# A change to a kernel

A Trainium2 kernel in Tile. Each change is traced through the code before it is run; then its result is given, and at the end why.

## The inputs

From the reference program:

~~~python
D_MODEL = 1024
BATCH = 1
SEQ = 1024
DEPTH = 1
MLA_HEADS = 8
MLA_Q_LORA = 256
MLA_KV_LORA = 128
MLA_NOPE = 64
MLA_ROPE = 32
MLA_V = 64
ROPE_THETA = 10000.0
Q_BLOCK = 128
GDN_HEADS = 4
GDN_DK = 128
GDN_DV = 128
GDN_CONV = 5
GDN_CHUNK = 64
D_FF = 4 * D_MODEL
EPS = 1e-6
MLA_WIDTH = MLA_HEADS * MLA_V
GDN_QK = GDN_HEADS * GDN_DK
GDN_WIDTH = GDN_HEADS * GDN_DV
GDN_QKV = 2 * GDN_QK + GDN_WIDTH
IN_SPLITS = (MLA_Q_LORA, MLA_KV_LORA, MLA_ROPE, GDN_QKV,
             GDN_HEADS, GDN_HEADS, GDN_HEADS, GDN_HEADS,
             GDN_WIDTH, D_MODEL, D_MODEL)
D_IN = (MLA_Q_LORA + MLA_KV_LORA + MLA_ROPE + GDN_QKV + 4 * GDN_HEADS
        + GDN_WIDTH + 2 * D_MODEL)
kernel_name = "hybrid_mla_gdn_gated_merge_encoder"
_drawn_inputs = setup_inputs
def setup_inputs(seed: int = 0) -> dict:
    key = jax.random.key(seed)
    ks = jax.random.split(key, 24)
    f32 = jnp.float32
    def nrm(k, shape, fan_in):
        return jax.random.normal(k, shape, f32) * (fan_in ** -0.5)
    def gain(k, shape):
        return 1.0 + 0.01 * jax.random.normal(k, shape, f32)
    x = jax.random.normal(ks[0], (BATCH, SEQ, D_MODEL), f32)
    offset = jax.random.randint(ks[1], (BATCH, 1), 0, 1024, dtype=jnp.int32)
    positions = (jnp.arange(SEQ, dtype=jnp.int32)[None, :] + offset).astype(jnp.int32)
    a_f = jax.random.uniform(ks[10], (DEPTH, GDN_HEADS), f32, 1.0, 16.0)
    a_b = jax.random.uniform(ks[11], (DEPTH, GDN_HEADS), f32, 1.0, 16.0)
    dt_f = jnp.exp(jax.random.uniform(ks[12], (DEPTH, GDN_HEADS), f32, math.log(1e-3), math.log(1e-1)))
    dt_b = jnp.exp(jax.random.uniform(ks[13], (DEPTH, GDN_HEADS), f32, math.log(1e-3), math.log(1e-1)))
    return {
        "x": x,
        "positions": positions,
        "norm1_w": gain(ks[2], (DEPTH, D_MODEL)),
        "w_in": nrm(ks[3], (DEPTH, D_MODEL, D_IN), D_MODEL),
        "q_norm_w": gain(ks[4], (DEPTH, MLA_Q_LORA)),
        "w_uq": nrm(ks[5], (DEPTH, MLA_Q_LORA, MLA_HEADS * (MLA_NOPE + MLA_ROPE)), MLA_Q_LORA),
        "kv_norm_w": gain(ks[6], (DEPTH, MLA_KV_LORA)),
        "w_ukv": nrm(ks[7], (DEPTH, MLA_KV_LORA, MLA_HEADS * (MLA_NOPE + MLA_V)), MLA_KV_LORA),
        "conv_w": nrm(ks[8], (DEPTH, GDN_CONV, GDN_QKV), GDN_CONV),
        "a_log_f": jnp.log(a_f),
        "dt_bias_f": dt_f + jnp.log(-jnp.expm1(-dt_f)),
        "a_log_b": jnp.log(a_b),
        "dt_bias_b": dt_b + jnp.log(-jnp.expm1(-dt_b)),
        "gdn_norm_w": gain(ks[9], (DEPTH, GDN_DV)),
        "w_proj_a": nrm(ks[14], (DEPTH, MLA_WIDTH, D_MODEL), MLA_WIDTH),
        "w_proj_b": nrm(ks[15], (DEPTH, GDN_WIDTH, D_MODEL), GDN_WIDTH),
        "w_out": nrm(ks[16], (DEPTH, D_MODEL, D_MODEL), D_MODEL),
        "norm2_w": gain(ks[17], (DEPTH, D_MODEL)),
        "w_ff1": nrm(ks[18], (DEPTH, D_MODEL, D_FF), D_MODEL),
        "w_ff2": nrm(ks[19], (DEPTH, D_FF, D_MODEL), D_FF),
        "final_norm_w": gain(ks[20], (D_MODEL,)),
    }
def setup_inputs(seed=0):
    import zlib
    import numpy as np
    out = dict(_drawn_inputs(seed))
    spreads = {}
    factors = {'norm1_w': 8.0,
     'q_norm_w': 29.255,
     'kv_norm_w': 32.392,
     'a_log_b': 4.549,
     'gdn_norm_w': 38.088,
     'norm2_w': 37.686,
     'final_norm_w': 35.236}
    for name, (base, spread) in spreads.items():
        noise = np.random.default_rng([zlib.crc32(name.encode()), seed]).standard_normal(out[name].shape)
        drawn = base * np.exp(spread * noise) if base else spread * noise
        out[name] = __import__('jax').numpy.asarray(drawn.astype(out[name].dtype))
    for name, factor in factors.items():
        out[name] = (out[name] * factor).astype(out[name].dtype)
    return out
~~~

## The kernel

This version passes the check below. Parts that the changes do not touch are left out, as marked.

~~~python
import math
from contextlib import ExitStack
import numpy as np
import concourse.bass as bass
import concourse.tile as tile
from concourse import mybir
from concourse._compat import with_exitstack
from concourse.masks import make_identity
F32 = mybir.dt.float32
F32R = mybir.dt.float32r
I32 = mybir.dt.int32
AF = mybir.ActivationFunctionType
ALU = mybir.AluOpType
AX = mybir.AxisListType
PSUM = bass.MemoryType.PSUM
DRAM = bass.MemoryType.DRAM
D = 1024
S = 1024
DFF = 4096
NH = 8
H = 4
C = 128
N = S // C
EPS = 1e-6
SCALE = 1.0 / math.sqrt(96.0)
GMIN = -120.0
MAGIC = 12582912.0
HALF = 512
ZAT = 8
NUNIT = 32
NFILL = 5
class Mem:
    def __init__(self, pool, tag, n):
        self.pool, self.tag, self.n = pool, tag, n
        self.live, self.k, self.peak = 0, 0, 0
    def alloc(self, r=False):
        self.live += 1
        self.k += 1
        self.peak = max(self.peak, self.live)
        assert self.live <= self.n, "no room"
        t = self.pool.tile([128, 1024], F32R if r else F32, tag=self.tag,
                           name=f"{self.tag}{self.k}", bufs=self.n)
        return Buf(self, t, r)
    def pair(self):
        return self.alloc(True), self.alloc(True)
class Buf:
    def __init__(self, mem, t, r):
        self.mem = mem
        self.r = t if r else None
        self.ap = t.bitcast(F32) if r else t
    def free(self):
        self.mem.live -= 1
def bc(ap, n):
    return ap.unsqueeze(2).to_broadcast([ap.shape[0], ap.shape[1], n])
def bcm(ap, n):
    return ap.unsqueeze(1).to_broadcast([ap.shape[0], n, ap.shape[1]])
@with_exitstack
def block_kernel(ctx: ExitStack, tc: tile.TileContext, xT, pos, cpar, gpar, w_in, w_uq, w_ukv,
                 w_proj, w_out, w_ff1, w_ff2, out, dbg=None):
    nc = tc.nc
    V, G, A, T = nc.vector, nc.gpsimd, nc.scalar, nc.tensor
    cp = ctx.enter_context(tc.tile_pool(name="cp", bufs=1))
    wp = ctx.enter_context(tc.tile_pool(name="wp", bufs=1))
    psA = ctx.enter_context(tc.tile_pool(name="psA", bufs=2, space=PSUM))
    psB = ctx.enter_context(tc.tile_pool(name="psB", bufs=4, space=PSUM))
    dr = ctx.enter_context(tc.tile_pool(name="dr", bufs=1, space=DRAM))
    def dump(name, ap):
        if dbg is not None and name in dbg:
            nc.sync.dma_start(dbg[name], ap)
    up = ctx.enter_context(tc.tile_pool(name="up", bufs=1))
    mem, fill = Mem(up, "u", NUNIT), Mem(up, "f", NFILL)
    bp = ctx.enter_context(tc.tile_pool(name="bp", bufs=1))
    sp = ctx.enter_context(tc.tile_pool(name="sp", bufs=1))
    def big(name):
        return bp.tile([128, 4096], F32, tag="b", name=name)
    def pa(name):
        return psA.tile([128, 1024], F32, tag="A", name=name)
    def pb(name):
        return psB.tile([128, 512], F32, tag="B", name=name)
    ident = cp.tile([128, 128], F32, name="ident")
    make_identity(nc, ident)
    ones = cp.tile([128, 128], F32, name="ones")
    V.memset(ones, 1.0)
    par = cp.tile([128, cpar.shape[1]], F32, name="par")
    nc.sync.dma_start(par, cpar)
    gp = cp.tile([64, 2], F32, name="gp")
    nc.sync.dma_start(gp, gpar)
    N1, N2, NF, QN, KVN, GN, CW, FREQ, PHI = 0, 8, 16, 24, 26, 27, 28, 88, 89
    def pcol(i):
        return par[:, i:i + 1]
    eps_t = cp.tile([128, 4], F32, name="eps_t")
    V.memset(eps_t[:, 0:1], EPS)
    V.memset(eps_t[:, 1:2], 128.0 * EPS * EPS)
    V.memset(eps_t[:, 2:3], 1.0)
    def wtile(src, name, eng=None):
        raw = wp.tile([128, 1024], F32, tag="wraw", name=f"{name}_r", bufs=3)
        nc.sync.dma_start(raw, src)
        hi = wp.tile([128, 1024], F32R, tag="whi", name=f"{name}_h", bufs=2)
        A.copy(hi, raw)
        lo = wp.tile([128, 1024], F32R, tag="wlo", name=f"{name}_l", bufs=2)
        (eng or V).tensor_tensor(lo, raw, hi.bitcast(F32), ALU.subtract)
        return hi, lo
    HS = [slice(0, HALF), slice(HALF, 2 * HALF)]
    def mm_pass(ps, w, x, start, stop):
        for sl in HS:
            T.matmul(ps[:, sl], w, x[:, sl], start=start, stop=stop)
    def mm3(ps, w, k0, xs):
        n = len(xs)
        for k, x in enumerate(xs):
            wk = w[0][:, (k0 + k) * 128:(k0 + k + 1) * 128]
            mm_pass(ps, wk, x[0].r, k == 0, False)
            mm_pass(ps, wk, x[1].r, False, False)
        for k, x in enumerate(xs):
            mm_pass(ps, w[1][:, (k0 + k) * 128:(k0 + k + 1) * 128], x[0].r, False, k == n - 1)
    def split(h, l, src, eng=V):
        A.copy(h.r, src)
        eng.tensor_tensor(l.r, src, h.ap, ALU.subtract)
    def sum_bc(tiles, name):
        ps = pa(name)
        for i, t in enumerate(tiles):
            for hf in range(2):
                T.matmul(ps[:, hf * HALF:(hf + 1) * HALF], ones, t[:, hf * HALF:(hf + 1) * HALF],
                         start=i == 0, stop=i == len(tiles) - 1)
        return ps
    nosync = mybir.DependencyInfo(mybir.DependencyClass.NoSync, mybir.DependencyReason.DATA)
    def rsqrt(dst, ps, scale, eps, m, t, after=None, eng=V):
        if after is not None:
            pre = A.preload_act_table_set("natural_log_exp_and_others")
            tc.add_manual_dep(pre.ins, after.ins.name, nosync, reason="table")
        ln = A.activation(dst, ps, AF.Ln, bias=eps, scale=scale)
        if after is not None:
            tc.add_manual_dep(ln.ins, pre.ins.name, nosync, reason="table")
        A.activation(dst, dst, AF.Exp, scale=-0.5)
        A.activation(t, dst, AF.Square)
        A.activation(m, ps, AF.Identity, bias=eps, scale=scale)
        eng.tensor_tensor(t, t, m, ALU.mult)
        eng.tensor_scalar(t, t, -0.5, 1.5, ALU.mult, ALU.add)
        eng.tensor_tensor(dst, dst, t, ALU.mult)
    cnt = [0]
    def half(name):
        cnt[0] += 1
        return sp.tile([128, 512], F32, tag="s", name=f"{name}{cnt[0]}", bufs=4)
    def rsqrt_bc(dst, ps, scale, eps, after=None, eng=V):
        for i, sl in enumerate(HS):
            rsqrt(dst.ap[:, sl], ps[:, sl], scale, eps, half("m"), half("t"),
                  None if i else after, eng)
    xt = []
    for k in range(8):
        xt.append(mem.alloc())
        nc.sync.dma_start(xt[k].ap, xT[k * 128:(k + 1) * 128, :])
    wz = [wtile(w_in[0], "wi0", G), wtile(w_in[1], "wi1", G)]
    psn = [pb("ps_n1a"), pb("ps_n1b")]
    acc = fill.alloc()
    for k in range(8):
        sq = acc if k == 0 else fill.alloc()
        last = A.activation(sq.ap, xt[k].ap, AF.Square)
        if 0 < k < 7:
            V.tensor_tensor(acc.ap, acc.ap, sq.ap, ALU.add)
            sq.free()
    for sl, ps in zip(HS, psn):
        T.matmul(ps, ones, acc.ap[:, sl], start=True, stop=False)
    for sl, ps in zip(HS, psn):
        T.matmul(ps, ones, sq.ap[:, sl], start=False, stop=True)
    acc.free()
    sq.free()
    r1 = fill.alloc()
    for i in range(2):
        rsqrt(r1.ap[:, HS[i]], psn[i], 1.0 / D, eps_t[:, 0:1], half("m"), half("t"),
              None if i else last)
    pz = [pa("ps_z0"), pa("ps_z1")]
    xs = []
    for k in range(8):
        x = xt[k].ap
        V.scalar_tensor_tensor(x, x, pcol(N1 + k), r1.ap, ALU.mult, ALU.mult)
        h, l = mem.pair()
        split(h, l, x, G if k % 2 else V)
        xt[k].free()
        xs.append((h, l))
        wk = slice(k * 128, (k + 1) * 128)
        for ps, w in zip(pz, wz):
            mm_pass(ps, w[0][:, wk], h.r, k == 0, False)
            mm_pass(ps, w[0][:, wk], l.r, False, False)
            mm_pass(ps, w[1][:, wk], h.r, False, k == 7)
    r1.free()
    wi = [0]
    def z_tile():
        i = wi[0]
        wi[0] += 1
        if i < 2:
            return pz[i]
        w = wtile(w_in[i], f"wi{i}", G)
        ps = pa(f"ps_z{i}")
        mm3(ps, w, 0, xs)
        return ps
    def conv_tile(dst, ch, slow=False):
        z = z_tile()
        if slow:
            zt = fill.alloc()
            A.copy(zt.ap, z)
            z = zt.ap
        c = CW + ch * 5
        A.activation(dst, z, AF.Copy, scale=pcol(c + 2))
        for t in (0, 1, 3, 4):
            o = t - 2
            d0, d1 = max(0, -o), S - max(0, o)
            V.scalar_tensor_tensor(dst[:, d0:d1], z[:, d0 + o:d1 + o], pcol(c + t),
                                   dst[:, d0:d1], ALU.mult, ALU.add)
        if slow:
            zt.free()
        A.activation(dst, dst, AF.Silu)
    kT = [mem.alloc() for _ in range(H)]
    kn = cp.tile([128, 32], F32, name="kn")
    d_ks = dr.tile([H, 128, 1024], F32, name="d_ks")
    d_vs = dr.tile([H, 128, 1024], F32, name="d_vs")
    def stack(src, h, dram):
        t = fill.alloc()
        for q in range(2):
            pst = pb(f"ps_st{h}_{q}")
            for n in range(4):
                o = (q * 4 + n) * C
                T.transpose(pst[:, n * C:(n + 1) * C], src.ap[:, o:o + C], ident)
            A.copy(t.ap[:, HS[q]], pst)
        A.dma_start(dram[h], t.ap)
        return t
    def k_tile(h, slow=False):
        conv_tile(kT[h].ap, 4 + h, slow)
        t = stack(kT[h], h, d_ks)
        for n in range(N):
            ins = A.activation(t.ap[:, n * C:(n + 1) * C], t.ap[:, n * C:(n + 1) * C], AF.Square,
                               accum_out=kn[:, h * N + n:h * N + n + 1])
        t.free()
        return ins
    for h in range(2):
        k_tile(h, True)
    ps = z_tile()
    zm = mem.alloc()
    A.copy(zm.ap, ps)
    d_misc = dr.tile([16, 1024], F32, name="d_misc")
    G.dma_start(d_misc, zm.ap[0:16, :])
    for h in range(2, H):
        last = k_tile(h)
    vl1, vl2 = mem.alloc(), mem.alloc()
    (i_gc, i_be, i_r, i_kd, i_cw, i_br, i_a, i_b, i_c, i_s0, i_s1, i_s2) = range(12)
    def L(i, p=slice(0, 64), c=slice(None)):
        t = vl1 if i < 8 else vl2
        return t.ap.rearrange("p (q c) -> p q c", q=8)[p, i % 8, c]
# ... lines 247 to 252 left out
    A.activation(tb, tb, AF.Exp, scale=-1.0)
# ... lines 254 to 263 left out
    sm = cp.tile([64, 4], F32, name="sm")
# ... lines 265 to 271 left out
    rk = cp.tile([128, 64], F32, name="rk")
    rt = cp.tile([128, 64], F32, name="rt")
# ... lines 274 to 281 left out
    A.activation(kd, gc, AF.Exp, scale=-1.0, bias=sm[:, 1:2])
# ... lines 283 to 290 left out
    st = cp.tile([128, 6, 64], F32, name="st")
    V.tensor_copy(st, psv[:, 0:384].rearrange("p (a b) -> p a b", a=6))
    V.tensor_scalar(st[:, i_gc, :], st[:, i_gc, :], -1.0, None, ALU.mult)
    dg = cp.tile([64, 64], F32, name="dg")
# ... lines 295 to 297 left out
    egl = cp.tile([128, 64], F32, name="egl")
# ... lines 299 to 305 left out
    d_vl = dr.tile([4, 64, 128], F32, name="d_vl")
    for q, i in enumerate((i_s0, i_s1, i_s2, i_gc)):
        G.dma_start(d_vl[q], L(i))
    sv = cp.tile([128, 3, 64], F32, name="sv")
# ... lines 310 to 312 left out
    d_rt = dr.tile([2, 128, 1024], F32, name="d_rt")
# ... lines 314 to 343 left out
    d_g = dr.tile([H, N, 2, 64, 64], F32, name="d_g")
    Gv = []
    for h in range(H):
        t = mem.alloc()
        for q in range(2):
            psg = pb(f"ps_g{h}_{q}")
            for n in range(4):
                kc = kT[h].ap[:, (q * 4 + n) * C:(q * 4 + n + 1) * C]
                T.matmul(psg[:, n * C:(n + 1) * C], kc, kc, start=True, stop=True)
            A.copy(t.ap[:, HS[q]], psg)
        Gv.append(t.ap.rearrange("p (n c) -> p n c", n=N))
        for f in range(2):
            G.dma_start(d_g[h, :, f].rearrange("n a b -> a n b"),
                        Gv[h][f * 64:(f + 1) * 64, :, f * 64:(f + 1) * 64])
    SY = big("SY")
# ... lines 359 to 361 left out
    for q in range(4):
        a0 = q * 16
        sdt = mem.alloc()
        sd, sy = sdt.ap.rearrange("p (a b) -> p a b", a=16), SYv[:, a0:a0 + 16, :]
        V.tensor_tensor(sd, bc(sv[:, 0, a0:a0 + 16], 64), bcm(sv[:, 0, :], 16), ALU.subtract)
        V.tensor_scalar(sd, sd, 0.0, None, ALU.min)
        A.activation(sd, sd, AF.Exp)
        V.tensor_tensor(sy, sy, sd, ALU.mult)
        V.tensor_tensor(sy, sy, bc(sv[:, 1, a0:a0 + 16], 64), ALU.mult)
        V.tensor_tensor(sy, sy, bcm(sv[:, 2, :], 16), ALU.mult)
        G.affine_select(out=sy, in_=sy, pattern=[[1, 16], [-1, 64]], base=a0, channel_multiplier=0,
                        compare_op=ALU.is_gt, fill=0.0)
        sdt.free()
    G.memset(SY[:, ::65], 1.0)
    dump("sy0", SY)
    krs = mem.alloc()
    d_kr = dr.tile([64, 1024], F32, name="d_kr")
    G.tensor_tensor(zm.ap[q64], zm.ap[q64], an, ALU.mult)
    A.copy(krs.ap[64:96, :], zm.ap[96:128, :])
    A.copy(krs.ap[96:128, :], zm.ap[64:96, :])
    G.tensor_tensor(krs.ap[q64], krs.ap[q64], zm.ap[q64], ALU.add)
    A.dma_start(d_kr, krs.ap[q64])
# ... lines 384 to 386 left out
    for h in range(H):
        conv_tile(vT[h].ap, 8 + h, slow=True)
    for h in range(H):
        stack(vT[h], h, d_vs).free()
    for t in vT:
        t.free()
    tp = mem.alloc()
    for j in range(1, 63):
        m = 63 - j
        t = tp.ap[:, 0:m * j].rearrange("p (a b) -> p a b", a=m)
        V.tensor_tensor(t, SYv[:, j + 1:64, j:j + 1].to_broadcast([128, m, j]),
                        SYv[:, j:j + 1, 0:j].to_broadcast([128, m, j]), ALU.mult)
        V.tensor_tensor(SYv[:, j + 1:64, 0:j], SYv[:, j + 1:64, 0:j], t, ALU.add)
    tp.free()
    dump("sy1", SY)
    d_x = dr.tile([128, 64, 64], F32, name="d_x")
    A.dma_start(d_x, SYv)
    d_z = dr.tile([20, 128, 1024], F32, name="d_z")
    ng = [0]
    def gate():
        i = ng[0]
        ng[0] += 1
        ps = z_tile()
        t = fill.alloc()
        A.activation(t.ap, ps, AF.Silu if i < 4 else AF.Sigmoid)
        A.dma_start(d_z[i], t.ap)
        t.free()
    d_q = dr.tile([NH, 128, 1024], F32, name="d_q")
    d_k = dr.tile([NH // 2, 128, 1024], F32, name="d_k")
    d_v = dr.tile([8, 128, 512], F32, name="d_v")
    def lora_norm(count, dim, wcol, name):
        tiles = []
        ps = None
        for i in range(count):
            pz_ = z_tile()
            t = fill.alloc()
            A.copy(t.ap, pz_)
            tiles.append(t)
        ps = pa(name)
        for i, t in enumerate(tiles):
            for sl in HS:
                sq = half("q")
                A.activation(sq, t.ap[:, sl], AF.Square)
                T.matmul(ps[:, sl], ones, sq, start=i == 0, stop=i == count - 1)
        r = fill.alloc()
        rsqrt_bc(r, ps, 1.0 / dim, eps_t[:, 0:1], eng=G)
        res = []
        for i, t in enumerate(tiles):
            G.tensor_scalar(t.ap, t.ap, pcol(wcol + i), 1.0, ALU.mult, ALU.mult)
            G.tensor_tensor(t.ap, t.ap, r.ap, ALU.mult)
            hh, ll = mem.pair()
            split(hh, ll, t.ap, G)
            t.free()
            res.append((hh, ll))
        r.free()
        return res
    cqn = lora_norm(2, 256, QN, "ps_cq")
    gate()
    gate()
    ckn = lora_norm(1, 128, KVN, "ps_ck")[0]
    tabs = [mem.alloc(), mem.alloc()]
    for i in range(2):
        nc.sync.dma_start(tabs[i].ap, d_rt[i])
    for h in range(NH):
        if h % 4 == 0:
            wq = wtile(w_uq[h // 4], f"wq{h}", G)
        psq = pa(f"ps_q{h}")
        mm3(psq, wq, (h % 4) * 2, cqn)
        t = fill.alloc()
        A.copy(t.ap, psq)
        G.tensor_tensor(t.ap, t.ap, tabs[h % 2].ap, ALU.mult)
        A.dma_start(d_q[h], t.ap)
        t.free()
        if h % 2:
            gate()
    wkv = wtile(w_ukv, "wkv", G)
    for h in range(NH // 2):
        psk = pa(f"ps_kk{h}")
        mm3(psk, wkv, h, [ckn])
        t = fill.alloc()
        A.copy(t.ap, psk)
        A.dma_start(d_k[h], t.ap)
        t.free()
    for kb in range(8):
        ks = slice(kb * 128, (kb + 1) * 128)
        psv = pb(f"ps_vv{kb}")
        for i, (a, b) in enumerate(((0, 0), (0, 1), (1, 0))):
            T.matmul(psv, ckn[a].r[:, ks], wkv[b][:, 512:1024], start=i == 0, stop=i == 2)
        t = half("v")
        A.copy(t, psv)
        A.dma_start(d_v[kb], t)
    for a, b in cqn + [ckn]:
# ... lines 479 to 482 left out
    while ng[0] < ZAT:
        gate()
    d_gc = d_vl[3]
    OFv = []
    for i in range(2):
# ... lines 488 to 490 left out
        for p0, b0, j0 in ((64, i * 16, 0), (0, 32 + i * 16, 64)):
            p = slice(p0, p0 + 64)
            A.dma_start(odv[p], d_gc[b0:b0 + 16, j0:j0 + 64].unsqueeze(0)
                              .to_broadcast([64, 16, 64]))
            V.tensor_tensor(odv[p], bc(st[p, i_gc, b0:b0 + 16], 64), odv[p], ALU.add)
            A.activation(odv[p], odv[p], AF.Exp, scale=-1.0)
            for e in range(2):
                V.tensor_tensor(ofv[p, e * 8:(e + 1) * 8], Gv[i * 2 + e][p, :, j0:j0 + 64],
                                odv[p, e * 8:(e + 1) * 8], ALU.mult)
            V.tensor_tensor(ofv[p], ofv[p], bc(st[p, i_br, b0:b0 + 16], 64), ALU.mult)
        OFv.append(ofv)
        od.free()
    for h in range(H):
# ... lines 504 to 506 left out
    ZF, ZB = [], []
    ZFb = big("ZF")
    def z_assemble(g):
        bs = slice(g * 8, (g + 1) * 8)
        zb = mem.alloc()
        ZF.append(ZFb[:, g * 1024:(g + 1) * 1024].rearrange("p (b c) -> p b c", b=8))
        ZB.append(zb.ap.rearrange("p (b c) -> p b c", b=8))
        zf, zb = ZF[g], ZB[g]
        xx, tx = fill.alloc(), fill.alloc()
        xf, x2_ = (xx.ap.rearrange("p (t b c) -> p t b c", t=2, b=8)[:, i] for i in range(2))
        tt = tx.ap.rearrange("p (t b c) -> p t b c", t=2, b=8)[:, 0]
# ... lines 518 to 523 left out
        of = OFv[g // 2][:, (g % 2) * 8:(g % 2 + 1) * 8]
        ptz, ptx = pb(f"ptz{g}"), pb(f"ptx{g}")
        for b in range(8):
            o = slice(b * 64, (b + 1) * 64)
            T.transpose(ptz[lo, o], xf[lo, b, :], ident[lo, lo])
            T.matmul(ptz[hi, o], xf[hi, b, :], ident[hi, hi], start=True, stop=True)
            T.matmul(ptx[hi, o], zb[hi, b, hi], ident[hi, hi], start=True, stop=True)
        pz3 = ptz.rearrange("p (b c) -> p b c", b=8)
        A.copy(zf[lo, :, lo], pz3[lo])
        V.tensor_copy(zf[hi, :, hi], pz3[hi])
        A.copy(x2_[hi], ptx.rearrange("p (b c) -> p b c", b=8)[hi])
        pt1 = pb(f"pt1{g}")
        for b in range(8):
            o = slice(b * 64, (b + 1) * 64)
            T.matmul(pt1[lo, o], of[hi, b, :], zf[hi, b, hi], start=True, stop=True)
            T.matmul(pt1[hi, o], of[lo, b, :], zb[lo, b, lo], start=True, stop=True)
        V.tensor_tensor(tt, pt1.rearrange("p (b c) -> p b c", b=8), bc(st[:, i_r, bs], 64), ALU.mult)
        pt2 = pb(f"pt2{g}")
        for b in range(8):
            o = slice(b * 64, (b + 1) * 64)
            T.matmul(pt2[lo, o], xf[lo, b, :], tt[lo, b, :], start=True, stop=True)
            T.matmul(pt2[hi, o], x2_[hi, b, :], tt[hi, b, :], start=True, stop=True)
        p23 = pt2.rearrange("p (b c) -> p b c", b=8)
        A.mul(zf[lo, :, hi], p23[lo], -1.0)
        A.mul(zb[hi, :, lo], p23[hi], -1.0)
        V.tensor_tensor(zf, zf, bc(st[:, i_be, bs], 128), ALU.mult)
        V.tensor_tensor(zb, zb, bc(st[:, i_be, 32 + g * 8:40 + g * 8], 128), ALU.mult)
        xx.free()
        tx.free()
    for g in range(4):
        z_assemble(g)
        gate()
    mem.live -= 2
    qT = [mem.alloc() for _ in range(H)]
    for h in range(H):
        conv_tile(qT[h].ap, h, slow=True)
    while ng[0] < 20:
        gate()
    for h, l in xs:
        h.free()
        l.free()
    KST, VST = [mem.alloc() for _ in range(H)], [mem.alloc() for _ in range(H)]
    for h in range(H):
        nc.sync.dma_start(VST[h].ap, d_vs[h])
        nc.sync.dma_start(KST[h].ap, d_ks[h])
    def nh(lst, n, h):
        return lst[h].ap[:, n * C:(n + 1) * C]
    KQ = []
    for n2 in range(N // 2):
        psq = pa(f"ps_kq{n2}")
        for n in (2 * n2, 2 * n2 + 1):
            cs = slice(n * C, (n + 1) * C)
            for h in range(H):
                o = (n % 2) * 512 + h * 128
                T.matmul(psq[:, o:o + 128], kT[h].ap[:, cs], qT[h].ap[:, cs], start=True, stop=True)
        t = mem.alloc()
        rcol = st[:, i_r, 0:32].rearrange("p (h n) -> p n h", h=H)[:, 2 * n2:2 * n2 + 2, :]
        V.tensor_tensor(t.ap.rearrange("p (n h c) -> p n h c", n=2, h=H),
                        psq.rearrange("p (n h c) -> p n h c", n=2, h=H),
                        rcol.unsqueeze(3).to_broadcast([128, 2, H, C]), ALU.mult)
        KQ.append(t)
    OT = [mem.alloc().ap for _ in range(H)]
    state = [None, None]
    hsl = [slice(h * 128, (h + 1) * 128) for h in range(H)]
    prep = {}
    def scan_prep(step, d):
        n = step if d == 0 else N - 1 - step
        cs = slice(n * C, (n + 1) * C)
        t0 = fill.alloc()
        ar, qs = t0.ap[:, 0:512], t0.ap[:, 512:1024]
        arv = ar.rearrange("p (h c) -> p h c", h=H)
        src = d_gc.rearrange("(d h n) c -> d n h c", d=2, h=H)[d, n]
        nc.sync.dma_start(arv, src.unsqueeze(0).to_broadcast([128, H, C]))
        if step:
            A.activation(qs, ar, AF.Exp)
            for h in range(H):
                G.tensor_tensor(qs[:, hsl[h]], qs[:, hsl[h]], qT[h].ap[:, cs], ALU.mult)
        sg = 1 if d == 0 else -1
        G.affine_select(out=arv, in_=arv, pattern=[[0, H], [sg, C]], base=0,
                        channel_multiplier=-sg, compare_op=ALU.is_ge, fill=-1e6)
        for h in range(H):
            c = d * 32 + h * N + n
            A.activation(ar[:, hsl[h]], ar[:, hsl[h]], AF.Exp, bias=st[:, i_gc, c:c + 1])
        V.tensor_tensor(ar, ar, KQ[n // 2].ap[:, (n % 2) * 512:(n % 2 + 1) * 512], ALU.mult)
        prep[step, d] = t0, ar, qs
    def st_k(c):
        step, d, n, cs, cols = c["key"]
        c["t1"] = mem.alloc()
        c["R"], c["vn"] = c["t1"].ap[:, 0:512], c["t1"].ap[:, 512:1024]
        if step:
            pk = pb(f"ps_k{d}_{n}")
            for h in range(H):
                T.matmul(pk[:, hsl[h]], kT[h].ap[:, cs], state[d][:, hsl[h]], start=True, stop=True)
            for h in range(H):
                V.scalar_tensor_tensor(c["R"][:, hsl[h]], pk[:, hsl[h]],
                                       st[:, i_cw, cols[h]:cols[h] + 1], nh(VST, n, h),
                                       ALU.mult, ALU.add)
    def st_v(c):
        step, d, n, cs, cols = c["key"]
        Zd = ZF if d == 0 else ZB
        pv = pb(f"ps_v{d}_{n}")
        for h in range(H):
            T.matmul(pv[:, hsl[h]], Zd[h][:, n, :], c["R"][:, hsl[h]] if step else nh(VST, n, h),
                     start=True, stop=True)
        if step < N - 1:
            V.tensor_tensor(c["R"].rearrange("p (h c) -> p h c", h=H),
                            pv.rearrange("p (h c) -> p h c", h=H),
                            bc(st[:, i_kd, cols[0]:cols[3] + 1:N], 128), ALU.mult)
        A.copy(c["vn"], pv)
    def st_s(c):
        step, d, n, cs, cols = c["key"]
        c["S"] = state[d]
        if step == N - 1:
            return
        pd = pb(f"ps_d{d}_{n}")
        for h in range(H):
            T.matmul(pd[:, hsl[h]], nh(KST, n, h), c["R"][:, hsl[h]], start=True, stop=True)
        Sn = half("S")
        if step:
            for h in range(H):
                V.scalar_tensor_tensor(Sn[:, hsl[h]], state[d][:, hsl[h]],
                                       egl[:, cols[h]:cols[h] + 1], pd[:, hsl[h]],
                                       ALU.mult, ALU.add)
        else:
            V.tensor_copy(Sn, pd)
        state[d] = Sn
    def st_o(c):
        step, d, n, cs, cols = c["key"]
        t0, ar, qs = prep.pop((step, d))
        po = pa(f"ps_o{d}_{n}")
        for h in range(H):
            if step:
                T.matmul(po[:, hsl[h]], c["S"][:, hsl[h]], qs[:, hsl[h]], start=True, stop=False)
            T.matmul(po[:, hsl[h]], c["vn"][:, hsl[h]], ar[:, hsl[h]], start=not step, stop=True)
        for h in range(H):
            if step < N // 2:
                A.copy(OT[h][:, cs], po[:, hsl[h]])
            else:
                V.tensor_tensor(OT[h][:, cs], OT[h][:, cs], po[:, hsl[h]], ALU.add)
        t0.free()
        c["t1"].free()
    qk = {}
    def load_head(h):
        odd = h % 2
        q, k = fill.alloc(), fill.alloc()
        nc.sync.dma_start(q.ap, d_q[h])
        nn, rp = slice(odd * 64, odd * 64 + 64), slice(64 - odd * 64, 128 - odd * 64)
        nc.sync.dma_start(k.ap[nn], d_k[h // 2, nn])
        nc.sync.dma_start(k.ap[rp], d_kr)
        qk[h] = mem.pair(), mem.pair()
        for x, (a, b) in zip((q, k), qk[h]):
            split(a, b, x.ap, G)
            x.free()
    Ps, PTs = {}, {}
    def attn_scores(h, qb):
        (qh, ql), (kh, kl) = qk[h]
        qsl = slice(qb * 128, (qb + 1) * 128)
        pss = pa(f"ps_s{h}_{qb}")
        for i, (a, b) in enumerate(((qh, kh), (qh, kl), (ql, kh))):
            for sl in HS:
                T.matmul(pss[:, sl], a.r[:, qsl], b.r[:, sl], start=i == 0, stop=i == 2)
        sx = sp.tile([128, 2], F32, tag="sx", name=f"sx{h}_{qb}", bufs=6)
        V.tensor_reduce(sx[:, 0:1], pss, AX.X, ALU.max, negate=True)
        P = mem.alloc()
        A.activation(P.ap, pss, AF.Exp, bias=sx[:, 0:1], accum_out=sx[:, 1:2])
        V.reciprocal(sx[:, 1:2], sx[:, 1:2])
        G.tensor_scalar(P.ap, P.ap, sx[:, 1:2], 1.0, ALU.mult, ALU.mult)
        Ps[h, qb] = P
        if qb == N - 1:
            for p in qk.pop(h):
                for t in p:
                    t.free()
    def attn_transpose(h, qb):
        qp, qq = divmod(qb, 2)
        if qq == 0:
            PTs[h, qp] = [mem.pair() for _ in range(2)]
        P = Ps.pop((h, qb))
        for kg in range(2):
            pt = pb(f"ps_pt{h}_{qb}_{kg}")
            for k in range(4):
                ko = (kg * 4 + k) * 128
                T.transpose(pt[:, k * 128:(k + 1) * 128], P.ap[:, ko:ko + 128], ident)
            p3 = pt.rearrange("p (k c) -> p k c", k=4)
            hh, ll = PTs[h, qp][kg]
            hv, hf_, lv = (x.rearrange("p (k c) -> p k c", k=4)[:, :, qq * 128:(qq + 1) * 128]
                           for x in (hh.r, hh.ap, ll.r))
            A.copy(hv, p3)
            V.tensor_tensor(lv, p3, hf_, ALU.subtract)
        P.free()
    def attn_out(h, qp):
        nope, rope = slice(0, 64), slice(64, 128)
        if h % 2:
            nope, rope = rope, nope
        PT = PTs.pop((h, qp))
        pso = pb(f"ps_pv{h}_{qp}")
        for kg in range(2):
            for k in range(4):
                kb = kg * 4 + k
                for i in range(2):
                    T.matmul(pso[:, 0:256], VC[kb].r[:, h * 128:(h + 1) * 128],
                             PT[kg][i].r[:, k * 256:(k + 1) * 256],
                             start=kb == 0 and i == 0, stop=kb == 7 and i == 1)
            for t in PT[kg]:
                t.free()
        tmp = sp.tile([128, 256], F32, tag="so", name=f"so{h}_{qp}", bufs=2)
        A.copy(tmp[nope], pso[rope, 0:256])
        V.tensor_tensor(OA[h // 2][nope, qp * 256:(qp + 1) * 256], pso[nope, 0:256],
                        tmp[nope], ALU.add)
    for d in range(2):
        scan_prep(0, d)
    for step in range(N):
        if step == N - 1:
            for t in KQ + KST:
                t.free()
            load_head(0)
        cc = []
        for d in range(2):
            n = step if d == 0 else N - 1 - step
            cc.append({"key": (step, d, n, slice(n * C, (n + 1) * C),
                               [d * 32 + h * N + n for h in range(H)])})
        for i, f in enumerate((st_k, st_v, st_s, st_o)):
            for c in cc:
                f(c)
            if i == 1 and step + 1 < N:
                for d in range(2):
                    scan_prep(step + 1, d)
    for t in VST + kT:
        t.free()
    mem.live -= 4
    d_s = dr.tile([H, 128, 1024], F32, name="d_s")
    for h in range(H):
        A.activation(qT[h].ap, qT[h].ap, AF.Square, scale=128.0 * math.sqrt(EPS))
        nc.sync.dma_start(d_s[h], qT[h].ap)
        qT[h].free()
    def delta_norm(h):
        o = OT[h]
        t1 = fill.alloc()
        nc.sync.dma_start(t1.ap, d_s[h])
        ps = pa(f"ps_on{h}")
        for sl in HS:
            sq = half("o")
            A.activation(sq, o[:, sl], AF.Square)
            T.matmul(ps[:, sl], ones, sq, start=True, stop=False)
            T.matmul(ps[:, sl], ones, t1.ap[:, sl], start=False, stop=True)
        r = fill.alloc()
        rsqrt_bc(r, ps, 1.0 / 128.0, eps_t[:, 1:2])
        V.scalar_tensor_tensor(o, o, pcol(GN), r.ap, ALU.mult, ALU.mult)
        nc.sync.dma_start(t1.ap, d_z[h])
        G.tensor_tensor(o, o, t1.ap, ALU.mult)
        t1.free()
        r.free()
    VC = []
    def load_v(kb):
        raw = half("v")
        nc.sync.dma_start(raw, d_v[kb])
        t = mem.alloc(True)
        VC.append(t)
        p4 = raw.rearrange("p (e t v) -> p e t v", t=2, v=64)
        v5 = t.r.rearrange("p (e t c) -> p e t c", t=2, c=128)
        f5 = t.ap.rearrange("p (e t c) -> p e t c", t=2, c=128)
        for t in range(2):
            hs, ls = (slice(0, 64), slice(64, 128)) if t == 0 else (slice(64, 128), slice(0, 64))
            A.copy(v5[:, :, t, hs], p4[:, :, t, :])
            G.tensor_tensor(v5[:, :, t, ls], p4[:, :, t, :], f5[:, :, t, hs], ALU.subtract)
    OAb = big("OA")
    OA = [OAb[:, i * 1024:(i + 1) * 1024] for i in range(4)]
    items = [(h, qb) for h in range(NH) for qb in range(N)]
    LEAD, LAG = 2, 1
    for i in range(-LEAD, len(items) + LAG):
        if 0 <= i + LEAD < len(items):
            h, qb = items[i + LEAD]
            attn_scores(h, qb)
            if qb == 4 and h + 1 < NH:
                load_head(h + 1)
        if i == -1:
            for kb in range(8):
                load_v(kb)
        if 0 <= i < len(items):
            attn_transpose(*items[i])
            if items[i][1] == 5 and items[i][0] % 2 == 0:
                delta_norm(items[i][0] // 2)
        if i >= LAG and items[i - LAG][1] % 2:
            h, qb = items[i - LAG]
            attn_out(h, qb // 2)
    for t in VC:
        t.free()
    oab = []
    for src in OA + OT:
        a, b = mem.pair()
        split(a, b, src)
        oab.append((a, b))
    mem.live -= 4
    mg = []
    for m in range(8):
        w = wtile(w_proj[m], f"wp{m}")
        sg = [fill.alloc(), fill.alloc()]
        for i in range(2):
            nc.sync.dma_start(sg[i].ap, d_z[4 + i * 8 + m])
        for i in range(2):
            ps = pa(f"ps_p{m}_{i}")
            mm3(ps, w, i * 4, oab[i * 4:i * 4 + 4])
            V.tensor_tensor(sg[i].ap, ps, sg[i].ap, ALU.mult)
        G.tensor_tensor(sg[0].ap, sg[0].ap, sg[1].ap, ALU.add)
        a, b = mem.pair()
        split(a, b, sg[0].ap)
        sg[0].free()
        sg[1].free()
        mg.append((a, b))
    for a, b in oab:
        a.free()
        b.free()
    YB = big("YB")
    Y = [YB[:, i * 1024:(i + 1) * 1024] for i in range(4)] + [fill.alloc().ap for _ in range(4)]
    x2 = []
    xsq = fill.alloc()
    for m in range(8):
        w = wtile(w_out[m], f"wo{m}")
        nc.sync.dma_start(Y[m], xT[m * 128:(m + 1) * 128, :])
        ps = pa(f"ps_w{m}")
        mm3(ps, w, 0, mg)
        V.tensor_tensor(Y[m], ps, Y[m], ALU.add)
        for hf in range(2):
            sl = slice(hf * HALF, (hf + 1) * HALF)
            if m == 0:
                A.activation(xsq.ap[:, sl], Y[m][:, sl], AF.Square)
            else:
                sq = half("q")
                A.activation(sq, Y[m][:, sl], AF.Square)
                G.tensor_tensor(xsq.ap[:, sl], xsq.ap[:, sl], sq, ALU.add)
        a, b = mem.pair()
        A.activation(a.r, Y[m], AF.Copy, scale=pcol(N2 + m))
        V.scalar_tensor_tensor(b.r, Y[m], pcol(N2 + m), a.ap, ALU.mult, ALU.subtract)
        x2.append((a, b))
    for a, b in mg:
        a.free()
# ... lines 859 to 861 left out
    ps = sum_bc([xsq.ap], "ps_n2")
    xsq.free()
    r2 = fill.alloc()
    rsqrt_bc(r2, ps, 1.0 / D, eps_t[:, 0:1])
    NG = 8
    us = {}
    def ff1(g):
        us[g] = []
        for i in range(4):
            f = g * 4 + i
            w = wtile(w_ff1[f], f"w1_{f}")
            ps = pa(f"ps_f{f}")
            mm3(ps, w, 0, x2)
            a, b = mem.pair()
            for hf in range(2):
                sl = slice(hf * HALF, (hf + 1) * HALF)
                t = half("t")
                V.scalar_tensor_tensor(t, ps[:, sl], 0.0, r2.ap[:, sl], ALU.max, ALU.mult)
                A.activation(a.r[:, sl], t, AF.Square)
                V.tensor_tensor(t, t, t, ALU.mult)
                V.tensor_tensor(b.r[:, sl], t, a.ap[:, sl], ALU.subtract)
            us[g].append((a, b))
    def ff2(g):
        for mp in range(4):
            w = wtile(w_ff2[g * 4 + mp], f"w2_{g}_{mp}")
            for mm in range(2):
                m = mp * 2 + mm
                ps = pa(f"ps_y{g}_{m}")
                mm3(ps, w, mm * 4, us[g])
                V.tensor_tensor(Y[m], ps, Y[m], ALU.add)
        for a, b in us[g]:
            a.free()
            b.free()
# ... lines 895 to 905 left out
        sq = xsq if m == 0 else mem.alloc()
# ... lines 907 to 917 left out
def _blocks(w, kt=8):
    k, m = w.shape
    return np.ascontiguousarray(w.reshape(k // 128, 128, m // 128, 128).transpose(2, 1, 0, 3)
                                .reshape(m // 128, 128, k))
def _layout(i):
# ... lines 923 to 936 left out
    cpar[64:128, 88] = np.tile(inv, 4)
# ... lines 938 to 971 left out
_ORDER = ["xT", "pos", "cpar", "gpar", "w_in", "w_uq", "w_ukv", "w_proj", "w_out", "w_ff1", "w_ff2"]
def kernel(**inputs):
    import concourse.bacc as bacc
    from concourse.bass_utils import run_bass_kernel_spmd
    arrays = _layout(inputs)
    nc = bacc.Bacc("TRN2", target_bir_lowering=False, num_devices=1)
    args = [nc.dram_tensor(n, arrays[n].shape, mybir.dt.from_np(arrays[n].dtype),
                           kind="ExternalInput").ap() for n in _ORDER]
    out = nc.dram_tensor("outT", (D, S), F32, kind="ExternalOutput").ap()
    with tile.TileContext(nc) as tc:
        block_kernel(tc, *args, out)
    r = run_bass_kernel_spmd(nc, [arrays], core_ids=[0])
    return np.ascontiguousarray(r.results[0]["outT"].T)[None]
~~~

## The check

Each version is built for the chip and then run in the instruction-level simulator with its race detector on. The run must end, and the outputs must be finite and agree with the reference within bounds. A version can fail by a data race, a semaphore race, a deadlock, NaN or inf, wrong values, a read of memory that it has not written, or a refusal by the build. The simulator fills memory that was never written with NaN and refuses most reads of bytes that still belong to an earlier tile. Tile gives a tile its slot at its first write; tiles of one tag take their slots in the order in which the code first writes them, while other ready work may be reordered; a deadlock over slots is found when the kernel is built. The race detector takes semaphore waits and drains, with what follows from them, as order. Queue order serves between TensorE's matmuls and transposes, except in the row-tile case below; on another engine it does not order a compute instruction's write after an earlier compute instruction's read, whatever the distance. It also counts as data races, when nothing orders them, two engines on one PSUM bank and 32-partition quadrant, reads included; two matmuls from different row tiles of one tiling mode into one bank and quadrant; and two Pool instructions in which different Q7 cores both read or both write the same 16 partitions, the cores being counted from each operand's start partition. A wait on an engine's compute instruction covers its earlier compute instructions. Most reads of SBUF or PSUM bytes last written under another tensor's name are refused, padding included.

## Change 1, to the kernel above

~~~diff
--- before.py
+++ after.py
@@ -29,6 +29,8 @@
 ZAT = 8
 NUNIT = 32
 NFILL = 5
+HQ = 1
+DQ = 5
 class Mem:
     def __init__(self, pool, tag, n):
         self.pool, self.tag, self.n = pool, tag, n
@@ -123,13 +125,15 @@
                          start=i == 0, stop=i == len(tiles) - 1)
         return ps
     nosync = mybir.DependencyInfo(mybir.DependencyClass.NoSync, mybir.DependencyReason.DATA)
+    def ln_exp_table(after):
+        pre = A.preload_act_table_set("natural_log_exp_and_others")
+        tc.add_manual_dep(pre.ins, after.ins.name, nosync, reason="table")
+        def before(ins):
+            tc.add_manual_dep(ins.ins, pre.ins.name, nosync, reason="table")
+        return before
     def rsqrt(dst, ps, scale, eps, m, t, after=None, eng=V):
-        if after is not None:
-            pre = A.preload_act_table_set("natural_log_exp_and_others")
-            tc.add_manual_dep(pre.ins, after.ins.name, nosync, reason="table")
-        ln = A.activation(dst, ps, AF.Ln, bias=eps, scale=scale)
-        if after is not None:
-            tc.add_manual_dep(ln.ins, pre.ins.name, nosync, reason="table")
+        before = ln_exp_table(after) if after is not None else lambda ins: None
+        before(A.activation(dst, ps, AF.Ln, bias=eps, scale=scale))
         A.activation(dst, dst, AF.Exp, scale=-0.5)
         A.activation(t, dst, AF.Square)
         A.activation(m, ps, AF.Identity, bias=eps, scale=scale)
@@ -408,9 +412,10 @@
         ng[0] += 1
         ps = z_tile()
         t = fill.alloc()
-        A.activation(t.ap, ps, AF.Silu if i < 4 else AF.Sigmoid)
+        ins = A.activation(t.ap, ps, AF.Silu if i < 4 else AF.Sigmoid)
         A.dma_start(d_z[i], t.ap)
         t.free()
+        return ins
     d_q = dr.tile([NH, 128, 1024], F32, name="d_q")
     d_k = dr.tile([NH // 2, 128, 1024], F32, name="d_k")
     d_v = dr.tile([8, 128, 512], F32, name="d_v")
@@ -426,10 +431,10 @@
         for i, t in enumerate(tiles):
             for sl in HS:
                 sq = half("q")
-                A.activation(sq, t.ap[:, sl], AF.Square)
+                last = A.activation(sq, t.ap[:, sl], AF.Square)
                 T.matmul(ps[:, sl], ones, sq, start=i == 0, stop=i == count - 1)
         r = fill.alloc()
-        rsqrt_bc(r, ps, 1.0 / dim, eps_t[:, 0:1], eng=G)
+        rsqrt_bc(r, ps, 1.0 / dim, eps_t[:, 0:1], last, G)
         res = []
         for i, t in enumerate(tiles):
             G.tensor_scalar(t.ap, t.ap, pcol(wcol + i), 1.0, ALU.mult, ALU.mult)
@@ -558,7 +563,7 @@
     for h in range(H):
         conv_tile(qT[h].ap, h, slow=True)
     while ng[0] < 20:
-        gate()
+        last = gate()
     for h, l in xs:
         h.free()
         l.free()
@@ -603,7 +608,9 @@
                         channel_multiplier=-sg, compare_op=ALU.is_ge, fill=-1e6)
         for h in range(H):
             c = d * 32 + h * N + n
-            A.activation(ar[:, hsl[h]], ar[:, hsl[h]], AF.Exp, bias=st[:, i_gc, c:c + 1])
+            ins = A.activation(ar[:, hsl[h]], ar[:, hsl[h]], AF.Exp, bias=st[:, i_gc, c:c + 1])
+            if step == 0:
+                before(ins)
         V.tensor_tensor(ar, ar, KQ[n // 2].ap[:, (n % 2) * 512:(n % 2 + 1) * 512], ALU.mult)
         prep[step, d] = t0, ar, qs
     def st_k(c):
@@ -671,8 +678,12 @@
         nc.sync.dma_start(k.ap[nn], d_k[h // 2, nn])
         nc.sync.dma_start(k.ap[rp], d_kr)
         qk[h] = mem.pair(), mem.pair()
+        yield
         for x, (a, b) in zip((q, k), qk[h]):
-            split(a, b, x.ap, G)
+            for sl in HS:
+                A.copy(a.r[:, sl], x.ap[:, sl])
+                G.tensor_tensor(b.r[:, sl], x.ap[:, sl], a.ap[:, sl], ALU.subtract)
+                yield
             x.free()
     Ps, PTs = {}, {}
     def attn_scores(h, qb):
@@ -729,13 +740,15 @@
         A.copy(tmp[nope], pso[rope, 0:256])
         V.tensor_tensor(OA[h // 2][nope, qp * 256:(qp + 1) * 256], pso[nope, 0:256],
                         tmp[nope], ALU.add)
+    before = ln_exp_table(last)
     for d in range(2):
         scan_prep(0, d)
     for step in range(N):
         if step == N - 1:
             for t in KQ + KST:
                 t.free()
-            load_head(0)
+            for _ in load_head(0):
+                pass
         cc = []
         for d in range(2):
             n = step if d == 0 else N - 1 - step
@@ -757,19 +770,22 @@
         qT[h].free()
     def delta_norm(h):
         o = OT[h]
-        t1 = fill.alloc()
+        t1, r = fill.alloc(), fill.alloc()
         nc.sync.dma_start(t1.ap, d_s[h])
-        ps = pa(f"ps_on{h}")
         for sl in HS:
+            ps = pb(f"ps_on{h}")
             sq = half("o")
             A.activation(sq, o[:, sl], AF.Square)
-            T.matmul(ps[:, sl], ones, sq, start=True, stop=False)
-            T.matmul(ps[:, sl], ones, t1.ap[:, sl], start=False, stop=True)
-        r = fill.alloc()
-        rsqrt_bc(r, ps, 1.0 / 128.0, eps_t[:, 1:2])
-        V.scalar_tensor_tensor(o, o, pcol(GN), r.ap, ALU.mult, ALU.mult)
+            T.matmul(ps, ones, sq, start=True, stop=False)
+            T.matmul(ps, ones, t1.ap[:, sl], start=False, stop=True)
+            yield
+            rsqrt(r.ap[:, sl], ps, 1.0 / 128.0, eps_t[:, 1:2], half("m"), half("t"))
+            yield
         nc.sync.dma_start(t1.ap, d_z[h])
-        G.tensor_tensor(o, o, t1.ap, ALU.mult)
+        for sl in HS:
+            V.scalar_tensor_tensor(o[:, sl], o[:, sl], pcol(GN), r.ap[:, sl], ALU.mult, ALU.mult)
+            G.tensor_tensor(o[:, sl], o[:, sl], t1.ap[:, sl], ALU.mult)
+            yield
         t1.free()
         r.free()
     VC = []
@@ -784,27 +800,33 @@
         for t in range(2):
             hs, ls = (slice(0, 64), slice(64, 128)) if t == 0 else (slice(64, 128), slice(0, 64))
             A.copy(v5[:, :, t, hs], p4[:, :, t, :])
-            G.tensor_tensor(v5[:, :, t, ls], p4[:, :, t, :], f5[:, :, t, hs], ALU.subtract)
+            V.tensor_tensor(v5[:, :, t, ls], p4[:, :, t, :], f5[:, :, t, hs], ALU.subtract)
     OAb = big("OA")
     OA = [OAb[:, i * 1024:(i + 1) * 1024] for i in range(4)]
     items = [(h, qb) for h in range(NH) for qb in range(N)]
     LEAD, LAG = 2, 1
+    side = []
     for i in range(-LEAD, len(items) + LAG):
         if 0 <= i + LEAD < len(items):
             h, qb = items[i + LEAD]
             attn_scores(h, qb)
-            if qb == 4 and h + 1 < NH:
-                load_head(h + 1)
+            if qb == HQ and h + 1 < NH:
+                side.append(load_head(h + 1))
         if i == -1:
             for kb in range(8):
                 load_v(kb)
         if 0 <= i < len(items):
             attn_transpose(*items[i])
-            if items[i][1] == 5 and items[i][0] % 2 == 0:
-                delta_norm(items[i][0] // 2)
+            if items[i][1] == DQ and items[i][0] % 2 == 0:
+                side.append(delta_norm(items[i][0] // 2))
         if i >= LAG and items[i - LAG][1] % 2:
             h, qb = items[i - LAG]
             attn_out(h, qb // 2)
+        if side and next(side[0], side) is side:
+            side.pop(0)
+            if side:
+                next(side[0])
+    assert not side
     for t in VC:
         t.free()
     oab = []
~~~

### Trace

1. The hunks in order:
   - `HQ = 1` and `DQ = 5` are added.
   - `rsqrt`'s table preload moves into `ln_exp_table(after)`, which returns a `before` function.
   - `gate` returns its ACTIVATE, and `lora_norm` passes its last Square as `after`.
   - The final gate loop keeps `last`, and the step-0 `scan_prep` Exp is tied to a preload.
   - `load_head` becomes a generator whose splits run by halves (tags u and f).
   - `load_head(0)` is drained at once.
   - `delta_norm` becomes a generator. Its `ps_on` moves from tag A to two half tiles of tag B, and its multiplies run by halves.
   - `load_v`'s subtraction moves from Pool to Vector.
   - A `side` list advances one generator once per attention iteration.

2. Names. `before` in `scan_prep` is a closure over the function-level `before = ln_exp_table(last)`, which is assigned just before the first `scan_prep(0, d)`. Inside `rsqrt` the name is local. `lora_norm`'s `last` is also local. Is the outer `last` a late gate? The gates issued are 2, then 4 in the odd heads, then up to `ZAT` = 8, then 4 beside `z_assemble`, giving 12. `while ng[0] < 20` therefore runs 8 times and binds `last` to gate 19. Closed.

3. Preload edges. `pre` follows `after`, and the Ln or Exp follows `pre`. All are on the Scalar queue and in the order in which the code emits them, so no cycle arises. The step-0 Exps come after the preload in the code. The edges carry no data, so values do not change.

4. `load_v` on Vector. `v5[:, :, t, ls]` is SBUF F32R, and `p4` and `f5` are SBUF with all 128 partitions and the same start. The operands are legal. `f5` reads what `A.copy(v5[:, :, t, hs], ...)` wrote just before, and Tile adds the wait between Scalar and Vector.

5. `delta_norm` by halves. `ps = pb(...)` is [128, 512], one bank. The two matmuls with start True then False cover exactly that tile, so the accumulation group is whole. `r.ap[:, sl]` is written per half before the multiplies read it. `t1` is reloaded from `d_z[h]` after both matmuls have read it in code order, so Tile orders the write after those reads. Is tag B too tight? Between the matmul and its `rsqrt`, one iteration writes two `pt` tiles and at most one `pso`. That is four with `ps_on`, against `bufs=4`, and `ps_on`'s reader depends on none of their later releases. No cycle is seen.

6. Counts. `fill`: only the head of `side` is running, so at most two `f` units are held by it, against `NFILL` = 5. On a hand-over, `t1.free()` and `r.free()` run before the next generator allocates. `mem`: the worst moment, two heads of `qk` (8) with `VC` (8), `OT` (4), three P and two groups of PT (8), was already met when loading at qb 4 through 7. The earlier start lengthens this without raising the peak, so the assertion does not newly trip.

7. The first trips of `side`. Do the splits of a head all come before its first `attn_scores`? `load_head` has one yield after the DMAs and four after the half splits, so five yields, and the sixth `next` ends it. For head 1: at i = -1, items[1] = (0,1), the generator is appended and advanced (DMAs). At i = 0 and 1 come q's halves, at i = 2 and 3 k's halves, and at i = 4 it ends and is popped. `attn_scores(1, 0)` comes at i = 6. Head 1 is in time.

8. A middle trip. `delta_norm(0)` is appended at i = 5, since items[5] = (0,5). It has 2 × 2 yields in the first loop and 2 in the last, six in all, so the seventh `next` ends it:
   - i = 5: first squares and matmuls.
   - i = 6: rsqrt of half 0.
   - i = 7: squares of half 1. Here items[9] = (1,1), so `load_head(2)` is appended behind it.
   - i = 8: rsqrt of half 1.
   - i = 9 and 10: the two multiply halves.
   - i = 11: exhausted, popped, and `next(side[0])` runs `load_head(2)`'s first part, which allocates `qk[2]` and issues the DMAs.
   - i = 12: q half 0. i = 13: q half 1.
   - i = 14: items[16] = (2,0), so `attn_scores(2, 0)` is emitted at the top of the iteration. The `side` line stands at the bottom.

   So when `attn_scores(2, 0)` is traced, `(qh, ql)` are full but nothing has written `kh` or `kl`. Their first writes, `A.copy(a.r[:, sl], ...)` and the Pool subtraction for k half 0, are emitted at the end of i = 14, and half 1 at the end of i = 15.

9. Does anything close this? `qk[2]` exists from i = 11, so `(qh, ql), (kh, kl) = qk[h]` raises no KeyError. The matmul `T.matmul(pss[:, sl], a.r[:, qsl], b.r[:, sl], ...)` with `b` = `kh` reads a tile without a producer. Tile takes dependencies from code order, so the later copy becomes a write after this read and cannot supply it. `mem.pair()` only makes the tiles, and a slot comes at the first write. The bytes read are therefore either without an owner, never written under that name, or another tile's. `attn_scores(2, 1)` at i = 15 likewise reads half 1 of `kh` and `kl` before it is written.

10. Other heads. `load_head(3)` waits behind `load_head(2)`, which ends at i = 16, and starts there; it is finished by i = 21, before `attn_scores(3, 0)` at i = 22. Heads 4 and 6 repeat the fault of head 2 with `delta_norm(1)` and `delta_norm(2)` in front. The last `delta_norm(3)` starts at i = 53 and ends at i = 59, so `assert not side` holds.

11. Weighing. The fault is in code order, certain on every schedule, and met at `attn_scores(2, 0)`: `kh` is read one step before its first write. The form should be a refused read of memory that this tile never wrote. If the read is instead bound to a slot first, NaN would be the next likeliest form. A build-time complaint about a tile without a slot is also conceivable. `_layout` and the inside of `z_assemble` are partly left out and do not bear on this. The forecast is failure by an unwritten read.

Verdict before the run: it reads memory that it has not written, or goes out of bounds (chance of passing: 3 in 100).

### Result

The version read memory that it had not written, or went out of bounds.

~~~text
RuntimeError: Attempt to read data for sbuf tensor u157_5011 (id: 464) accessed memory that's potentially conflicting with
  - u152_4939 (line 43, id: 455)
~~~

## Trying a fix

Steps 8 and 9 found it: `u157` is likely `kh` of head 2, read by `attn_scores(2, 0)` before any write; `u152`, five allocations earlier, fits a PT tile freed there. The repair must finish each `load_head` before its scores, so it goes ahead of a waiting `delta_norm`.

~~~diff
--- before.py
+++ after.py
@@ -812,5 +812,5 @@
             attn_scores(h, qb)
             if qb == HQ and h + 1 < NH:
-                side.append(load_head(h + 1))
+                side.insert(0, load_head(h + 1))
         if i == -1:
             for kb in range(8):
~~~

`load_head(2)` now runs from i = 7 to 12, and `attn_scores(2, 0)` comes at 14; heads 4 and 6 repeat this. The paused `delta_norm` stands after a `rsqrt` or a multiply half, so no `ps_on` tile stays open. It holds two `f` units beside two of the load, four of `NFILL` = 5. The last `delta_norm` still ends at i = 59. The remaining risk is a hidden race or slot cycle. Chance of passing: 88 in 100.

The patched version passed the check.

The check confirms that `kh` and `kl` are now written before their scores in heads 2, 4 and 6; the patched version was not run on a chip. The patch cures the fault and leaves the generators split by halves. It gives up finishing a begun `delta_norm` in one stretch, so its two `f` units stay held across a load. Reading `u157` as `kh` rests on a count that crosses left-out lines. No run tested the preload edges or the `load_v` hunk alone.

## Why change 1 failed

The rule, as step 9 has it, is that Tile takes dependencies from code order, so it orders a read only after writes already traced. Before the change, `load_head(h + 1)` emitted both splits whole at `qb == 4`, four iterations before `attn_scores(h + 1, 0)`. A chip would be harmed too: the code has the TensorEngine read operands not yet produced, so the scores of query blocks 0 and 1 of heads 2, 4 and 6 would be wrong (not run).

The trace in hindsight. Step 8 decided it, by running the shared list from i = 5 to i = 14; step 9 then showed that no line orders the copy before the read. The recount gives five yields for `load_head`, six for `delta_norm`, and head 3 finished at i = 21. Heads 4 and 6 are late in the same way: first steps at i = 27 and 43, scores at i = 30 and 46. Step 6's units add to 31 of `NUNIT` = 32.

The result settles step 9's open form, bytes of another tile, and step 11's alternatives of NaN or a build complaint. Steps 2 to 6 cleared the other hunks, which the patched version keeps; step 6's two `f` units become four once a load can pass a paused `delta_norm`, still within `NFILL` = 5. No second fault was named.

To carry over. When producers are spread over loop iterations through one queue of generators, count the `next` calls up to the first consumer with every other generator that can stand in front, not just for the first producer.
